# A change to a kernel

A Trainium2 kernel in raw Bass. Each change is traced through the code before it is run; then its result is given, and at the end why.

## The inputs

From the reference program:

~~~python
D_MODEL = 1024
BATCH = 1
SEQ = 512
DEPTH = 2
CTX_LEN = 256
GRID_W = 64
N_EVEN = (DEPTH + 1) // 2
N_ODD = DEPTH // 2
SSD_HEADS = 16
SSD_HEAD_DIM = 64
SSD_WIDTH = SSD_HEADS * SSD_HEAD_DIM
SSD_GROUPS = 2
SSD_STATE = 128
SSD_CHUNK = 128
CONV_K = 5
CONV_CH = SSD_WIDTH + 2 * SSD_GROUPS * SSD_STATE
GLA_HEADS = 4
GLA_KEY_DIM = 128
GLA_VAL_DIM = 256
GLA_K = GLA_HEADS * GLA_KEY_DIM
GLA_V = GLA_HEADS * GLA_VAL_DIM
GLA_RANK = 16
GLA_GATE_NORMALIZER = 16.0
GLA_CHUNK = 64
E_SPLITS = (SSD_WIDTH, CONV_CH, 2 * SSD_HEADS, GLA_K, GLA_K, GLA_V, GLA_V, 2 * GLA_RANK)
E_IN = SSD_WIDTH + CONV_CH + 2 * SSD_HEADS + 2 * GLA_K + 2 * GLA_V + 2 * GLA_RANK
E_MIX = SSD_WIDTH + GLA_V
ATT_HEADS = 16
ATT_KV_HEADS = 4
ATT_GROUP = ATT_HEADS // ATT_KV_HEADS
ATT_HEAD_DIM = 128
ATT_W = ATT_HEADS * ATT_HEAD_DIM
ATT_KV_W = ATT_KV_HEADS * ATT_HEAD_DIM
WINDOW = 128
ATT_BLOCK = 128
ROPE_BASE = 10000.0
ROPE_FREQS = ATT_HEAD_DIM // 4
O_IN = 2 * ATT_KV_W + 2 * ATT_W
def setup_inputs(seed: int = 0) -> dict:
    key = jax.random.key(seed)
    keys = list(jax.random.split(key, 32))
    f32 = jnp.float32
    def normal(shape, s):
        return jax.random.normal(keys.pop(), shape, f32) * s
    def gain(shape):
        return 1.0 + normal(shape, 0.02)
    E, O, D = N_EVEN, N_ODD, D_MODEL
    dt0 = jnp.exp(jax.random.uniform(keys.pop(), (E, 2, SSD_HEADS), f32, math.log(1e-3), math.log(1e-1)))
    a_log = jnp.log(jax.random.uniform(keys.pop(), (E, 2, SSD_HEADS), f32, 1.0, 16.0))
    return {
        'x': normal((BATCH, SEQ, D), 1.0),
        'c': normal((BATCH, D), 1.0),
        'ctx': normal((BATCH, CTX_LEN, D), 1.0),
        'c_ctx': normal((D,), 1.0),
        'e_norm': gain((E, D)),
        'e_mod_w': normal((E, D, 3 * D), 0.5 * D ** -0.5),
        'e_mod_b': normal((E, 3 * D), 0.02),
        'e_w_in': normal((E, D, E_IN), D ** -0.5),
        'e_conv_w': normal((E, CONV_K, CONV_CH), CONV_K ** -0.5),
        'e_conv_b': normal((E, CONV_CH), 0.02),
        'e_dt_bias': dt0 + jnp.log(-jnp.expm1(-dt0)),
        'e_a_log': a_log,
        'e_d_skip': gain((E, SSD_HEADS)),
        'e_ssd_norm': gain((E, SSD_WIDTH)),
        'e_gla_gate_w': normal((E, 2, GLA_RANK, GLA_K), GLA_RANK ** -0.5),
        'e_gla_gate_b': normal((E, 2, GLA_K), 0.1),
        'e_gla_norm': gain((E, GLA_V)),
        'e_w_out': normal((E, E_MIX, D), E_MIX ** -0.5),
        'o_norm': gain((O, D)),
        'o_mod_w': normal((O, D, 3 * D), 0.5 * D ** -0.5),
        'o_mod_b': normal((O, 3 * D), 0.02),
        'o_w_in': normal((O, D, O_IN), D ** -0.5),
        'o_q_norm': gain((O, ATT_HEAD_DIM)),
        'o_k_norm': gain((O, ATT_HEAD_DIM)),
        'o_sink': normal((O, ATT_HEADS), 0.5),
        'o_w_out': normal((O, ATT_W, D), ATT_W ** -0.5),
    }
def setup_inputs(seed=0):
    import zlib
    import numpy as np
    out = dict(_drawn_inputs(seed))
    spreads = {}
    factors = {'e_norm': 7.033,
     'e_conv_b': 8.0,
     'e_d_skip': 8.0,
     'e_ssd_norm': 8.0,
     'e_gla_gate_w': 2.702,
     'e_gla_gate_b': 8.0,
     'e_gla_norm': 8.0,
     'o_norm': 8.0,
     'o_mod_b': 8.0,
     'o_q_norm': 8.0,
     'o_k_norm': 8.0,
     'o_sink': 8.0}
    for name, (base, spread) in spreads.items():
        noise = np.random.default_rng([zlib.crc32(name.encode()), seed]).standard_normal(out[name].shape)
        drawn = base * np.exp(spread * noise) if base else spread * noise
        out[name] = jnp.asarray(drawn.astype(out[name].dtype))
    for name, factor in factors.items():
        out[name] = (out[name] * factor).astype(out[name].dtype)
    return out
~~~

## The kernel

This version passes the check below. Parts that the changes do not touch are left out, as marked.

~~~python
import concourse.bass as bass
from concourse import mybir
from contextlib import ExitStack
P = 128
DM = 1024
KT = DM // P
CTX, LAT = 256, 512
TOK = CTX + LAT
TT, CT = TOK // P, CTX // P
LT = TT - CT
SH, SD, SG, SN = 16, 64, 2, 128
SW = SH * SD
# ... lines 13 to 15 left out
GH, GK, GV, RANK = 4, 128, 256, 16
HALF = 64
AH, AKV, AD = 16, 4, 128
# ... lines 19 to 24 stand in the diff
E_Z = 0
E_XBC = E_Z + SW
E_DT = E_XBC + XB * P
E_Q = E_DT + 2 * SH
E_K = E_Q + GH * GK
E_V = E_K + GH * GK
E_G = E_V + GH * GV
# ... lines 32 to 37 left out
def even_odd_layers(nc, x, c, ctx_in, c_ctx, e_norm, e_mod_w, e_mod_b, e_w_in, e_conv_w, e_conv_b, e_dt_bias,
# ... lines 39 to 45 left out
    def sem(name):
        return es.enter_context(nc.semaphore(name))
    def spread(ap, axis, n):
        a = ap.unsqueeze(axis)
        shape = list(a.shape)
        shape[axis] = n
# ... lines 52 to 59 stand in the diff
        strict = [cst[:, C_GT:C_GT + P], cst[:, C_LT:C_LT + P]]
        ones = cst[:, C_ONE:C_ONE + P]
        chunk_ok = [cst[:, C_GF:C_GF + P], cst[:, C_GB:C_GB + P]]
        scan_keep = cst[:, C_SCAN:C_SCAN + NB]
# ... lines 64 to 73 left out
        gate_o = sb("gate_o", [P, DM])
        tail = sb("tail", [P, 3328])
# ... lines 76 to 81 stand in the diff
        y = slab(2)
        xs = slab(3)
        yT_ssd = arena[:, 3 * SLAB:4 * SLAB].rearrange("p (t k c) -> p t k c", t=TT, k=KT)
        bcT = arena[:, 4 * SLAB:4 * SLAB + 4 * TOK].rearrange("p (c t) -> p c t", c=4)
        b_tok = arena[:, 4 * SLAB + 3072:4 * SLAB + 4608].rearrange("p (t n) -> p t n", t=TT)
# ... lines 87 to 90 left out
        s5 = 5 * SLAB
# ... lines 92 to 99 left out
        junk = arena[:, 4 * SLAB:4 * SLAB + DM]
        w_small = tail[:, 0:512].rearrange("p (k n) -> p k n", k=KT)
        norm_bc = tail[:, 768:1792]
        lr_tok = tail[:, 512:704].rearrange("p (t n) -> p t n", t=TT)
        gate_w = tail[0:32, 1792:2816].rearrange("p (d n) -> p d n", d=2)
# ... lines 105 to 111 stand in the diff
        og = slab(0)
        S_gla = arena[:, s5:s5 + 2048].rearrange("p (d h e) -> p d h e", d=2, h=GH)
        def five(i):
            return arena[:, s5 + 2048 + 512 * i:s5 + 2560 + 512 * i]
# ... lines 116 to 120 left out
        gcs, gx = five(6), five(7)
        gl = tail[:, 2816:3328]
        grow, kk = spare[:, 0:512], spare[:, 512:1024]
        gshrink, ku = gate_o[:, 0:512], gate_o[:, 512:1024]
        mrow = tail[:, 1280:1792]
# ... lines 126 to 132 stand in the diff
        tables = arena[:, 3 * SLAB + 16384:6 * SLAB].rearrange("p (a t n) -> p a t n", a=4, t=LT)
        kT = arena[:, SLAB:SLAB + AKV * TOK].rearrange("p (h t) -> p h t", h=AKV)
        va = arena[:, SLAB + 3072:2 * SLAB].rearrange("p (t n) -> p t n", t=TT)
        amask = arena[:, 0:M_COLS]
        s2 = 2 * SLAB
        prob = [arena[:, s2 + 640 * i:s2 + 640 * (i + 1)] for i in (0, 1)]
        probT = [arena[:, s2 + 1280 + 640 * i:s2 + 1920 + 640 * i].rearrange("p (b q) -> p b q", b=5) for i in (0, 1)]
        ogate = [arena[:, s2 + 2560 + 512 * i:s2 + 3072 + 512 * i] for i in (0, 1)]
        ftmp = [arena[:, s2 + 3584 + 512 * i:s2 + 4096 + 512 * i] for i in (0, 1)]
        rp = [[tail[:, 2048 * b + 512 * i:2048 * b + 512 * (i + 1)] for i in range(4 if b == 0 else 2)] for b in (0, 1)]
        rp[1] += [spare[:, 0:512], spare[:, 512:1024]]
        qk_gain = sb("qk_gain", [P, 2, AD])
# ... lines 145 to 158 stand in the diff
        MB = 6
# ... lines 160 to 171 stand in the diff
        jobs += [("xbc", cc, part) for cc in range(XB) for part in (0, 1)]
        jobs += [("z", n, t) for n in range(2) for t in range(TT)]
# ... lines 174 to 182 stand in the diff
        BY_DVE, BY_ACT = {"sm", "v", "va"}, {"xbc", "z", "qk", "g", "sg"}
        def emptied(j):
            d = jobs[j][0] in BY_DVE
            return d, sum(jobs[i][0] in (BY_DVE if d else BY_ACT) for i in range(j + 1))
        ropes = [j for j in range(len(jobs)) if jobs[j][0] in ("k", "q")]
        mod_mm = [sem("mod_mm_e"), sem("mod_mm_o")]
        proj_mm = sem("proj_mm")
        eo_mm, eo_w = sem("eo_mm"), sem("eo_w")
        oo_mm, oo_w = sem("oo_mm"), sem("oo_w")
        used = {}
        for l in (0, 1):
# ... lines 194 to 205 stand in the diff
        x_in = [sem(f"x_in{t}") for t in range(TT)]
        x1_in = [sem(f"x1_in{t}") for t in range(TT)]
        tab_in, mask_in, gain_in = sem("tab_in"), sem("mask_in"), sem("gain_in")
        gw_zero, conv_zero, S_zero = sem("gw_zero"), sem("conv_zero"), sem("S_zero")
        vec_T, vec_c, silu_done = sem("vec_T"), sem("vec_copied"), sem("silu_done")
        mod_done = [sem("mod_done_e"), sem("mod_done_o")]
        mod_row, mod_tr, mod_add = sem("mod_row"), sem("mod_tr"), sem("mod_add")
        late_mods = [(0, b) for b in range(4, MB)] + [(1, b) for b in range(MB)]
        rstd_in, xn_done, ht_tr, ht_done = ([sem(f"{n}{l}") for l in (0, 1)] for n in ("rstd_in", "xn_done", "ht_tr", "ht_done"))
        proj_dve, proj_act = sem("proj_dve"), sem("proj_act")
        lr_tr, lr_done = sem("lr_tr"), sem("lr_done")
        conv_done, xbc_done = sem("conv_done"), sem("xbc_done")
        xs_tr, xs_done, b_done = sem("xs_tr"), sem("xs_done"), sem("b_done")
        dtraw, soft_in, ea_done, dta_done, y_init = (sem(n) for n in ("dtraw", "soft_in", "ea_done", "dta_done", "y_init"))
        cb_mm, d_mm, yo_mm, u_mm, yd_mm = (sem(n) for n in ("cb_mm", "d_mm", "yo_mm", "u_mm", "yd_mm"))
        ex_done, cbm_done, rd_done, dec_done, a_done = (sem(n) for n in ("ex_done", "cbm_done", "rd_done", "dec_done", "a_done"))
        xw_done, sscale, s_new, tmp_done, y_added = (sem(n) for n in ("xw_done", "s_scaled", "s_new", "tmp_done", "y_added"))
        yz_done, ssd_rstd, yn_done, yT_tr, yT_done = (sem(n) for n in ("yz_done", "ssd_rstd", "yn_done", "yT_tr", "yT_done"))
        g_zero = sem("gla_zero")
        lg_mm, lg_x, lg_sp, cs_done, e1_done, qd_done = (sem(n) for n in ("lg_mm", "lg_x", "lg_sp", "cs_done", "e1_done", "qd_done"))
        e2_done, ki_done, at_mm, am_done = (sem(n) for n in ("e2_done", "ki_done", "at_mm", "am_done"))
        ku_done, ku_tr, kut_done = (sem(n) for n in ("ku_done", "ku_tr", "kut_done"))
        inter_mm, gu_mm, gs_new, o_added = (sem(n) for n in ("inter_mm", "gla_u_mm", "gla_s_new", "o_added"))
        g_rstd, gn_done, gg_done, gT_tr, gT_done = (sem(n) for n in ("gla_rstd", "gla_normed", "gla_gated", "gT_tr", "gT_done"))
        gr_mm, gr_done = sem("gate_row_mm"), sem("gate_row_done")
        eo_done = sem("eo_done")
        gain_done, rk_rstd, rk_t0, rk_b, rk_a, rk_r, rk_tr, rk_done = (sem(n) for n in (
            "tables_done", "rk_rstd", "rk_t0", "rk_b", "rk_a", "rk_r", "rk_tr", "rk_done"))
        sink_done = sem("sink_done")
        s_mm, mx_done, p_done, p_tr, pt_a, pt_d, pv_mm = (sem(n) for n in ("s_mm", "mx_done", "p_done", "p_tr", "pt_act", "pt_dve", "pv_mm"))
# ... lines 236 to 241 stand in the diff
                n[0] += 1
                ins.then_inc(own, 1)
                eng.wait_ge(own, n[0])
            return do
        block = es.enter_context(nc.Block())
# ... lines 247 to 264 stand in the diff
                load(n)
            sp.wait_ge(ht_tr[1], 2 * KT)
            sp.wait_ge(xn_done[1], TT)
            sp.dma_start(amask, masks).then_inc(mask_in, 16)
            for n in range(oin_ch[2][0], len(chunks)):
                load(n)
            for n in range(2):
                for t in range(LT):
                    sp.wait_ge(fin_done, n * LT + t + 1)
                    sp.dma_start(out[0, P * t:P * (t + 1), NB * n:NB * (n + 1)],
                                 x1[:, CT + t, NB * n:NB * (n + 1)]).then_inc(out_done, 16)
            sp.wait_ge(out_done, 16 * 2 * LT)
        @block.gpsimd
        def _(pool):
            do = step(pool, pool_own)
# ... lines 280 to 301 left out
            for u in range(4 * TT + 1):
                if u < 4 * TT:
# ... lines 304 to 313 left out
                    pool.tensor_tensor(xw[u % 2].rearrange("p (h e) -> p h e", h=8), xdt[u % 2].rearrange("p (h e) -> p h e", h=8),
                                       spread(ex[:, 16 + 8 * g:24 + 8 * g], 2, SD), ALU.mult).then_inc(xw_done, 1)
                if u >= 1:
# ... lines 317 to 322 left out
                    if v >= 4:
                        pool.wait_ge(s_new, v - 3)
                    pool.tensor_tensor(Sg, Sg, spread(ex[:, 32 + 8 * g:40 + 8 * g], 2, SD), ALU.mult).then_inc(sscale, 1)
                    pool.wait_ge(tmp_done, v + 1)
                    if v >= 2:
# ... lines 328 to 338 stand in the diff
            def keys(i):
                d, t = i % 2, ORDER[i % 2][i // 2]
# ... lines 341 to 344 left out
                pool.tensor_tensor(heads4(kk), kT_g[:, :, P * t:P * (t + 1)], heads4(gshrink), ALU.mult).then_inc(ki_done, 1)
# ... lines 346 to 348 left out
                pool.tensor_tensor(ku.rearrange("p (h n) -> p h n", n=HALF), kk.rearrange("p (h n) -> p h n", n=HALF),
                                   spread(grow.rearrange("p (h n) -> p h n", n=HALF)[:, :, end], 2, HALF), ALU.mult).then_inc(ku_done, 1)
# ... lines 351 to 366 left out
            for r, j in enumerate(ropes):
                kind, n, t = jobs[j]
                t0, A, B, R = rp[r % 2]
# ... lines 370 to 390 left out
        def _(act):
            do = step(act, act_own)
            act.dma_start(cst[:, :], consts).then_inc(cst_in, 16)
            for r0, n, src in ((0, 8, c[0, :]), (8, 8, c_ctx[:]), (16, 8, e_norm[0, :]), (24, 24, e_mod_b[0, :]),
                               (48, 60, e_conv_w[0, :, :]), (108, 12, e_conv_b[0, :]), (120, 8, e_gla_gate_b[0, :, :])):
                src = src.rearrange("(r p) -> r p", p=P) if len(src.shape) == 1 else src.rearrange("k (r p) -> (k r) p", p=P)
# ... lines 397 to 399 left out
            for t in range(TT):
                src = ctx_in[0, P * t:P * (t + 1), :] if t < CT else x[0, P * (t - CT):P * (t - CT + 1), :]
                act.dma_start(xs[:, t, :], src).then_inc(x_in[t], 16)
            for c0, src in ((0, e_dt_bias[0, :, :].rearrange("a b -> (a b)")), (32, e_a_log[0, :, :].rearrange("a b -> (a b)")),
                            (64, e_d_skip[0, :]), (80, o_sink[0, :])):
                act.dma_start(bc_small[:, c0:c0 + src.shape[0]], src.partition_broadcast(P)).then_inc(bc_in, 16)
            act.wait_ge(vec_c, 1)
            act.activation(silu_c[:, :], banks(3)[:, 0:16], ACT.Silu).then_inc(silu_done, 1)
            def inv_rms(ss, width):
                do(act.activation(ss, ss, ACT.Copy, scale=1.0 / width, bias=EPS))
                do(act.activation(ss, ss, ACT.Ln))
                return act.activation(ss, ss, ACT.Exp, scale=-0.5)
            def token_rstd(l):
                src = (xs, x1)[l]
                ss = small[:, 96:96 + TT]
                for t in range(TT):
# ... lines 416 to 423 stand in the diff
                act.wait_ge(mod_mm[l], b + 1)
                if n >= 1:
                    act.wait_ge(mod_tr, n)
# ... lines 427 to 432 stand in the diff
                bank = banks(j % 2)
                if kind == "xbc":
# ... lines 435 to 439 left out
                    ins = act.activation(raw[n % 2][:, o0:o0 + w], bank[:, 0:w], ACT.Copy)
                elif kind == "z":
                    ins = act.activation(zs[:, t, NB * n:NB * (n + 1)], bank, ACT.Silu)
                elif kind == "qk":
                    o0, w = (0, CTX) if t == 0 else (CTX, LAT)
# ... lines 445 to 451 stand in the diff
            def conv_silu(cc):
                act.wait_ge(conv_done, cc + 1)
                dst = xT[:, cc, :] if cc < 8 else bcT[:, cc - 8, :]
                act.activation(dst[:, 0:CTX], cacc[cc % 2][:, 0:CTX], ACT.Silu)
                act.activation(dst[:, CTX:TOK], cacc[cc % 2][:, CTX + 2:TOK + 2], ACT.Silu).then_inc(xbc_done, 1)
            j = TT
            act.wait_ge(ht_tr[0], 2 * KT)
# ... lines 459 to 475 left out
            for t in range(TT):
                act.wait_ge(xs_tr, t + 1)
                act.activation(xs[:, t, :], banks(2 + 3 * (t % 2), 2), ACT.Copy).then_inc(xs_done, 1)
            for u in range(4 * TT):
                s, g = u // 2, u % 2
                if g == 0:
                    d = s % 2
                    act.wait_ge(cb_mm, s + 1)
                    if s >= 2:
# ... lines 485 to 494 stand in the diff
                for g in range(SG):
# ... lines 496 to 501 stand in the diff
                for t in range(TT):
                    act.wait_ge(tr, t + 1)
# ... lines 504 to 509 stand in the diff
            act.preload_act_table_set("natural_log_exp_and_others")
            act.wait_ge(a_done, 4 * TT)
            act.wait_ge(yd_mm, 4 * TT)
# ... lines 513 to 533 left out
            def tile_rstd(n):
                t = FIN[n]
                ss = small[:, 116 + GH * t:116 + GH * (t + 1)]
# ... lines 537 to 546 left out
            for i in range(2 * TT):
# ... lines 548 to 553 left out
                if i + 2 < 2 * TT:
                    exps(i + 2)
# ... lines 556 to 569 stand in the diff
                act.wait_ge(proj_mm, j + 1)
                if r >= 2:
                    act.wait_ge(rk_t0, r - 1)
                for h in range(4):
                    do(act.activation(vecs[:, 0:AD], banks(j % 2)[:, AD * h:AD * (h + 1)], ACT.Square, accum_out=ss[:, h:h + 1]))
                inv_rms(ss, AD).then_inc(rk_rstd, 1)
            def rope_T(r):
                kind, n, t = jobs[ropes[r]]
                act.wait_ge(rk_tr, r + 1)
                src = heads4(banks(2 + r % 2))
# ... lines 580 to 594 left out
            def probs(a):
# ... lines 596 to 600 left out
                act.activation(prob[a % 2][:, 0:nk], prob[a % 2][:, 0:nk], ACT.Exp, scale=-1.0, bias=small[:, 160 + h:161 + h],
                               accum_out=small[:, 176 + h:177 + h]).then_inc(p_done, 1)
# ... lines 603 to 627 left out
        def _(dve):
            do = step(dve, dve_own)
# ... lines 630 to 641 left out
            def normalise(l):
                dve.wait_ge(rstd_in[l], 1)
                src, dst = ((xs, xs), (x1, xn1))[l]
# ... lines 645 to 647 left out
                for q in range(2 * KT):
                    kt, s = q % KT, q // KT
                    t0, n = (CT, LT) if s == 0 else (0, CT)
# ... lines 651 to 665 left out
            for cc in range(XB):
# ... lines 667 to 670 left out
                for k in range(CONV_K):
                    w = vecs[:, V_CW + XB * k + cc:V_CW + XB * k + cc + 1]
                    src = raw[cc % 2][:, k:k + TOK + 2]
# ... lines 674 to 688 left out
            def decay_rhs(u):
# ... lines 690 to 693 left out
                dve.tensor_tensor(RD[u % 2], spread(dta[:, t, SH * d + 8 * g:SH * d + 8 * g + 8], 2, P), spread(incl[d], 1, 8),
                                  ALU.mult).then_inc(rd_done, 1)
            def mask_cb(s):
                dve.wait_ge(cb_mm, s + 1)
                dve.wait_ge(ex_done, s + 1)
                if s >= 2:
                    dve.wait_ge(a_done, 2 * (s - 1))
# ... lines 701 to 705 left out
            for u in range(4 * TT):
# ... lines 707 to 712 stand in the diff
                dve.wait_ge(cbm_done, s + 1)
                dve.tensor_tensor(Edec[u % 2], Edec[u % 2], spread(cbm[:, d, g, :], 1, 8), ALU.mult).then_inc(a_done, 1)
# ... lines 715 to 718 left out
                if u >= 1:
                    dve.wait_ge(y_added, u)
                do(dve.tensor_tensor(ytmp.rearrange("p (h e) -> p h e", h=8), banks(5).rearrange("p (h e) -> p h e", h=8),
                                     spread(ex[:, 8 * g:8 * g + 8], 2, SD), ALU.mult))
                dve.wait_ge(yd_mm, u + 1)
                dve.tensor_tensor(ytmp, ytmp, banks(4), ALU.add).then_inc(tmp_done, 1)
                dve.wait_ge(u_mm, u + 1)
# ... lines 726 to 731 stand in the diff
                dve.tensor_tensor(y[:, t, :], y[:, t, :], zs[:, t, :], ALU.mult).then_inc(yz_done, 1)
            dve.wait_ge(ssd_rstd, 1)
            dve.wait_ge(nb_in, 16)
            dve.wait_ge(yz_done, TT)
            for t in range(TT):
                for g in range(SG):
                    yg = y[:, t, GW * g:GW * (g + 1)]
# ... lines 739 to 749 stand in the diff
                if i >= 1:
                    dve.wait_ge(cs_done, i)
                dve.tensor_tensor(heads4(gx), heads4(banks(1)), spread(vecs[:, V_GB + 4 * d:V_GB + 4 * d + 4], 2, P), ALU.add).then_inc(lg_x, 1)
            def decays(i):
# ... lines 754 to 760 left out
                dve.tensor_tensor_scan(o_, scan_keep, i_, 0.0, ALU.mult, ALU.add).then_inc(cs_done, 1)
# ... lines 762 to 775 left out
            def states(i, a):
                d = i % 2
                half = a if d == 0 else 1 - a
# ... lines 779 to 809 left out
            for i in range(2 * TT):
# ... lines 811 to 829 left out
                states(i, 1)
                if i + 1 == len(late_mods):
# ... lines 832 to 850 stand in the diff
            for a in range(4):
                qk = a % 2
                g3 = spread(qk_gain[:, qk, :], 1, LT)
                sc = -float(AD) ** -0.5 if qk == 0 else 1.0
                dve.scalar_tensor_tensor(tables[:, a, :, :], tables[:, a, :, :], sc, g3, ALU.mult, ALU.mult).then_inc(gain_done, 1)
            dve.tensor_scalar(sink, sink, -1.0, None, ALU.mult).then_inc(sink_done, 1)
            dve.wait_ge(gain_done, 4)
            r = 0
            for j in range(JOBS_E, len(jobs)):
                kind, n, t = jobs[j]
                if kind == "va":
                    dve.wait_ge(proj_mm, j + 1)
                    dve.tensor_copy(va[:, t, :], banks(j % 2)).then_inc(proj_dve, 1)
                elif kind in ("k", "q"):
                    t0, A, B, R = rp[r % 2]
# ... lines 866 to 868 left out
                    ss = small[:, 140 + 4 * (r % 2):144 + 4 * (r % 2)]
# ... lines 870 to 883 left out
            def row_min(a):
# ... lines 885 to 890 left out
                dve.tensor_tensor_reduce(out=prob[a % 2][:, 0:nk], in0=banks(2 + 2 * (a % 2), 2)[:, 0:nk], in1=m, scale=1.0,
                                         scalar=sink[:, h:h + 1], op0=ALU.add, op1=ALU.min,
                                         accum_out=small[:, 160 + h:161 + h]).then_inc(mx_done, 1)
            for a in range(NA + 2):
# ... lines 895 to 912 left out
                if a >= 2 and (a - 2) % GRP == GRP - 1:
# ... lines 914 to 923 left out
                    dve.tensor_tensor(heads4(ogate[G % 2]), heads4(banks(0)), spread(dk, 2, AD), ALU.mult).then_inc(on_done, 1)
            dve.wait_ge(gr_done, 3)
            for n in range(2):
                for t in range(LT):
                    q = n * LT + t
                    dve.wait_ge(oo_mm, q + 1)
                    f = ftmp[q % 2]
                    do(dve.tensor_tensor(f, banks(q), gate_o[:, NB * n:NB * (n + 1)], ALU.mult))
                    xp = x1[:, CT + t, NB * n:NB * (n + 1)]
                    dve.tensor_tensor(xp, xp, f, ALU.add).then_inc(fin_done, 1)
        @block.tensor
# ... lines 935 to 942 stand in the diff
            pe.transpose(banks(3)[:, P:P + 32], vrow2, ident[0:32, 0:32]).then_inc(vec_T, 1)
            def modulation(l, b, bank):
                w = [arrived(n) for n in mod_ch[l][b]]
                for k in range(KT):
# ... lines 947 to 953 left out
            def transpose_h(l):
                src = (xs, xn1)[l]
                pe.wait_ge(xn_done[l], TT)
                for q in range(2 * KT):
                    kt, s = q % KT, q // KT
                    t0, n = (CT, LT) if s == 0 else (0, CT)
# ... lines 960 to 975 left out
            pe.wait_ge(ht_done[0], 2 * KT)
            pe.wait_ge(wsm_in, 32)
            def free_bank(j):
                if j >= 2:
                    d, n = emptied(j - 2)
                    pe.wait_ge(proj_dve if d else proj_act, n)
            def token_job(j, l, ch):
                t = jobs[j][2]
# ... lines 984 to 989 stand in the diff
                t0, n = (0, CT) if part == 0 else (CT, LT)
                for k in range(KT):
                    ins = mm(banks(j % 2)[:, 0:n * P], w[k // KH][:, k % KH, P * m:P * (m + 1)], hT[0][:, t0:t0 + n, k, :],
                             start=(k == 0), stop=(k == KT - 1))
                ins.then_inc(proj_mm, 1)
            j = 0
            for t in range(TT):
# ... lines 997 to 999 left out
                ins.then_inc(proj_mm, 1)
                j += 1
            while j < JOBS_SSD:
                kind, n, t = jobs[j]
# ... lines 1004 to 1052 left out
            for u in range(4 * TT):
# ... lines 1054 to 1069 left out
                ins.then_inc(yd_mm, 1)
            while j < JOBS_E:
                kind, n, t = jobs[j]
                if j == JOBS_QK:
                    for tt in range(TT):
# ... lines 1075 to 1079 left out
                        for k in range(KT):
                            ins = pe.transpose(banks(2 + 2 * (tt % 2), 2)[:, P * k:P * (k + 1)], y[:, tt, P * k:P * (k + 1)], ident)
# ... lines 1082 to 1094 stand in the diff
                    pe.wait_ge(lg_x, i)
                for h in range(GH):
                    ins = mm(banks(1)[:, P * h:P * (h + 1)], gate_w[:, d, GK * h:GK * (h + 1)], lrT[:, P * t:P * (t + 1)], start=True, stop=True)
# ... lines 1098 to 1122 left out
            def gla_chunk(i, a):
                d, t = i % 2, ORDER[i % 2][i // 2]
                half = a if d == 0 else 1 - a
# ... lines 1126 to 1130 left out
                for h in range(GH):
                    ins = mm(o3[r0:r0 + HALF, h, :], qdec[d][:, h, r0:r0 + HALF], S_gla[:, d, h, :], start=False, stop=True,
                             skip_group_check=True)
# ... lines 1134 to 1178 left out
            for q in range(3):
                l, s = (0, q) if q < 2 else (1, 0)
                if q < 2:
                    pe.wait_ge(gT_done, TT - 1 + q)
                else:
                    pe.wait_ge(gr_done, 1)
                for k in range(KT):
# ... lines 1186 to 1204 stand in the diff
                pe.wait_ge(rk_r, r + 1)
                if r >= 2:
                    pe.wait_ge(rk_done, r - 1)
                R = rp[r % 2][3]
# ... lines 1209 to 1211 left out
            first = JOBS_E
            for j in range(JOBS_E, len(jobs)):
                kind, n, t = jobs[j]
# ... lines 1215 to 1226 left out
            def scores(a):
                t, h = a // AH, a % AH
                kv = h // GRP
                lo, hi = max(t - 1, 0), min(t + 1, LT - 1)
                k0 = CTX + P * lo
# ... lines 1232 to 1248 left out
            for a in range(NA + 1):
                if a + 1 < NA:
                    scores(a + 1)
                if a >= 1:
# ... lines 1253 to 1255 left out
                    lo, hi = max(t - 1, 0), min(t + 1, LT - 1)
# ... lines 1257 to 1287 left out
def constants():
# ... lines 1289 to 1297 left out
    before = np.where(b >= a, 0, -NEG).astype(np.float32)
    after = np.where(b <= a, 0, -NEG).astype(np.float32)
    masks = np.concatenate([zero, zero, zero, after, zero, zero, before, zero, after], axis=1)
    grid, freqs, base = 64, AD // 4, 10000.0
# ... lines 1302 to 1308 left out
    ss = np.stack([sin, -sin], axis=2).reshape(LAT, AD)
# ... lines 1310 to 1313 left out
def kernel(**inputs):
# ... lines 1315 to 1320 left out
    for name in _INS + list(extra):
        a = np.ascontiguousarray(extra[name] if name in extra else inputs[name])
        arrays[f"in_{name}"] = a
        args.append(nc.dram_tensor(f"in_{name}", a.shape, mybir.dt.from_np(a.dtype), kind="ExternalInput").ap())
    args.append(nc.dram_tensor("out_x", (1, LAT, DM), mybir.dt.float32, kind="ExternalOutput").ap())
# ... lines 1326 to 1328 left out
~~~

## The check

Each version is built for the chip and then run in the instruction-level simulator with its race detector on. The run must end, and the outputs must be finite and agree with the reference within bounds. A version can fail by a data race, a semaphore race, a deadlock, NaN or inf, wrong values, a read of memory that it has not written, or a refusal by the build. The simulator fills memory that was never written with NaN and refuses most reads of bytes that still belong to an earlier tile.

## Change 1, to the kernel above

~~~diff
--- before.py
+++ after.py
@@ -19,6 +19,7 @@
 GRP = AH // AKV
 NB = 512
 KH = 4
+HB = 256
 SLOTS = 4
 EPS = 1e-6
 NEG = -1e30
@@ -52,8 +53,12 @@
         return a.broadcast_to(shape)
     with es:
         SLAB = TT * DM
+        f32r = mybir.dt.float32r
+        base = (nc.sbuf_base + 31) // 32 * 32
         arena = sb("arena", [P, 6 * SLAB])
         ring = sb("ring", [P, SLOTS, KH, NB])
+        slab_r = [nc.alloc_sbuf_tensor_at(f"slab_parts{i}", [P, SLAB], f32r, offset=base + 4 * SLAB * i) for i in range(6)]
+        ring_r = nc.alloc_sbuf_tensor_at("ring_parts", [P, SLOTS, KT, HB], f32r, offset=base + 4 * 6 * SLAB)
         cst = sb("cst", [P, C_COLS])
         ident = cst[:, C_ID:C_ID + P]
         incl = [cst[:, C_LE:C_LE + P], cst[:, C_GE:C_GE + P]]
@@ -76,6 +81,11 @@
         spare = sb("spare", [P, 1024])
         def slab(i, n=TT, w=DM):
             return arena[:, i * SLAB:i * SLAB + n * w].rearrange("p (n w) -> p n w", n=n)
+        def parts(i):
+            return slab_r[i][:, :].rearrange("p (t k c) -> p t k c", t=TT, k=KT)
+        h_hi, h_lo = parts(5), parts(0)
+        ys_hi, ys_lo = parts(2), parts(3)
+        yg_hi, yg_lo = parts(5), parts(1)
         hT = [arena[:, s * SLAB:(s + 1) * SLAB].rearrange("p (t k c) -> p t k c", t=TT, k=KT) for s in (0, 2)]
         zs = slab(1)
         xT = arena[:, 2 * SLAB:2 * SLAB + 8 * TOK].rearrange("p (c t) -> p c t", c=8)
@@ -105,7 +115,6 @@
         cbm = tail[:, 2816:3328].rearrange("p (d g n) -> p d g n", d=2, g=2)
         lrT = tail[0:32, 0:TOK]
         vv = slab(1)
-        yT_gla = arena[:, 1 * SLAB:2 * SLAB].rearrange("p (t k c) -> p t k c", t=TT, k=KT)
         gs = slab(2)
         qT_g = arena[:, 4 * SLAB:4 * SLAB + 4 * TOK].rearrange("p (c t) -> p c t", c=4)
         kT_g = arena[:, 4 * SLAB + 4 * TOK:5 * SLAB].rearrange("p (c t) -> p c t", c=4)
@@ -126,7 +135,8 @@
         sq_junk = dtv.rearrange("p t n -> p (t n)").bitcast(mybir.dt.bfloat16)[:, 0:GV]
         x1 = slab(0)
         gate_e = arena[:, 4 * SLAB:4 * SLAB + 2 * DM].rearrange("p (s n) -> p s n", s=2)
-        etmp = [five(0), five(1)]
+        etmp = [arena[:, 4 * SLAB + 2048 + HB * i:4 * SLAB + 2048 + HB * (i + 1)] for i in (0, 1)]
+        junk_o = arena[:, 4 * SLAB + 3072:4 * SLAB + 3072 + DM]
         xn1 = slab(3)
         qT = arena[:, 3 * SLAB:3 * SLAB + 8192].rearrange("p (t h c) -> p t h c", t=LT, h=AH)
         sg = arena[:, 3 * SLAB + 8192:3 * SLAB + 16384].rearrange("p (t n) -> p t n", t=LT)
@@ -145,14 +155,27 @@
         ps = es.enter_context(nc.psum_tensor("ps", [P, 8, NB], f32))
         def banks(b, n=1):
             return ps[:, b:b + n, :].rearrange("p b n -> p (b n)")
-        def halves(w, c0):
-            return [w[0, KH * P * k:KH * P * (k + 1), c0:c0 + NB].rearrange("(j p) n -> p j n", p=P)
-                    for k in range(w.shape[1] // (KH * P))]
-        chunks = []
+        def eo_out(n, t):
+            return ps[:, 3 * (n % 2) + t // 2, HB * (t % 2):HB * (t % 2 + 1)]
+        chunks, slot_of, arrivals, before, split = [], [], [], [], []
+        owner, loads = [None] * SLOTS, [0] * SLOTS
+        def add_chunk(src, slot, two):
+            n = len(chunks)
+            chunks.append(src)
+            slot_of.append(slot)
+            loads[slot] += 1
+            arrivals.append(loads[slot])
+            before.append((owner[slot], owner[slot + 2] if two else None))
+            split.append(two)
+            owner[slot] = n
+            if two:
+                owner[slot + 2] = n
+            return n
         def plan(w, c0):
-            first = len(chunks)
-            chunks.extend(halves(w, c0))
-            return list(range(first, len(chunks)))
+            return [add_chunk(w[0, KH * P * k:KH * P * (k + 1), c0:c0 + NB].rearrange("(j p) n -> p j n", p=P),
+                              len(chunks) % SLOTS, False) for k in range(w.shape[1] // (KH * P))]
+        def plan_split(w, c0, k0=0):
+            return add_chunk(w[0, P * k0:P * (k0 + KT), c0:c0 + HB].rearrange("(j p) n -> p j n", p=P), sum(split) % 2, True)
         complete = [max(i for i in range(2 * TT) if ORDER[i % 2][i // 2] == t) for t in range(TT)]
         FIN = sorted(range(TT), key=lambda t: complete[t])
         norm_at = {9: [0], 10: [1, 2], 11: [3]}
@@ -160,12 +183,12 @@
         mod_ch = [[plan(e_mod_w, NB * b) for b in range(4)], []]
         xbc_ch = [plan(e_w_in, E_XBC + NB * b) for b in range(XB // 4)]
         z_ch = [plan(e_w_in, E_Z + NB * b) for b in range(2)]
-        qk_ch = [plan(e_w_in, E_Q), plan(e_w_in, E_K)]
-        v_ch = [plan(e_w_in, E_V + NB * b) for b in range(2)]
-        g_ch = [plan(e_w_in, E_G + NB * b) for b in range(2)]
+        qk_ch = [plan_split(e_w_in, E_Q + HB * b) for b in range(4)]
+        v_ch = [plan_split(e_w_in, E_V + HB * b) for b in range(4)]
+        g_ch = [plan_split(e_w_in, E_G + HB * b) for b in range(4)]
         mod_ch[0] += [plan(e_mod_w, NB * b) for b in range(4, MB)]
         mod_ch[1] += [plan(o_mod_w, NB * b) for b in range(MB)]
-        eo_ch = [plan(e_w_out, NB * n) for n in range(2)]
+        eo_ch = [plan_split(e_w_out, HB * (q // 2), KT * (q % 2)) for q in range(8)]
         oin_ch = [plan(o_w_in, NB * b) for b in range(10)]
         oo_ch = [plan(o_w_out, NB * n) for n in range(2)]
         jobs = [("sm", 0, t) for t in range(TT)]
@@ -174,9 +197,16 @@
         JOBS_SSD = len(jobs)
         jobs += [("qk", cc, part) for cc in range(2 * GH) for part in (0, 1)]
         JOBS_QK = len(jobs)
-        jobs += [("v", n, t) for n in range(2) for t in range(TT)]
-        jobs += [("g", n, t) for n in range(2) for t in range(TT)]
+        jobs += [("v", n, t) for n in range(4) for t in range(TT)]
+        JOBS_V = len(jobs)
+        jobs += [("g", n, t) for n in range(4) for t in range(TT)]
         JOBS_E = len(jobs)
+        late = qk_ch + v_ch + g_ch
+        first_job = {}
+        for jj in range(JOBS_SSD, JOBS_E):
+            kind, n, t = jobs[jj]
+            first_job.setdefault({"qk": qk_ch[n // 2 % 4], "v": v_ch[n % 4], "g": g_ch[n % 4]}[kind], jj)
+        ready_at = {first_job[late[q - 1]] + (2 if q <= 4 else 3): late[q] for q in range(2, len(late))}
         jobs += [("k", 0, t) for t in range(TT)] + [("va", 1, t) for t in range(TT)]
         jobs += [("q", 2 + n, t) for n in range(4) for t in range(CT, TT)]
         jobs += [("sg", 6 + n, t) for n in range(4) for t in range(CT, TT)]
@@ -194,12 +224,18 @@
             for b, ch in enumerate(mod_ch[l]):
                 used.update({n: (mod_mm[l], b + 1) for n in ch})
         for jj, (kind, n, t) in enumerate(jobs):
-            ch = {"sm": [], "xbc": xbc_ch[n // 4 % 3], "z": z_ch[n % 2], "qk": qk_ch[n // GH % 2], "v": v_ch[n % 2], "g": g_ch[n % 2]}.get(kind, oin_ch[n % 10])
+            ch = {"sm": [], "xbc": xbc_ch[n // 4 % 3], "z": z_ch[n % 2], "qk": [qk_ch[n // 2 % 4]], "v": [v_ch[n % 4]],
+                  "g": [g_ch[n % 4]]}.get(kind, oin_ch[n % 10])
             used.update({m: (proj_mm, jj + 1) for m in ch})
         for n in range(2):
             for q in range(3):
-                used[eo_ch[n][q]], used[oo_ch[n][q]] = (eo_w, 3 * n + q + 1), (oo_w, 3 * n + q + 1)
-            used[eo_ch[n][3]], used[oo_ch[n][3]] = (eo_mm, TT * (n + 1)), (oo_mm, LT * (n + 1))
+                used[oo_ch[n][q]] = (oo_w, 3 * n + q + 1)
+            used[oo_ch[n][3]] = (oo_mm, LT * (n + 1))
+        for q in range(8):
+            used[eo_ch[q]] = (eo_w, q // 2 + 1) if q % 2 == 0 else (eo_mm, q // 2 + 1)
+        w_hi, w_lo = sem("w_hi"), sem("w_lo")
+        h_hi_done, h_lo_done, ys_hi_done, ys_lo_done, gT_hi_done = (sem(n) for n in (
+            "h_hi_done", "h_lo_done", "ys_hi_done", "ys_lo_done", "gT_hi_done"))
         ring_full = [sem(f"ring_full{i}") for i in range(SLOTS)]
         cst_in, vec_in, bc_in, wsm_in, gw_in, nb_in, nb2_in = [sem(n) for n in (
             "cst_in", "vec_in", "bc_in", "wsm_in", "gw_in", "ssd_norm_in", "gla_norm_in")]
@@ -236,6 +272,17 @@
         dk_done, ek_done, on_done, og_done, ot_tr, ot_done = (sem(n) for n in ("dk_done", "ek_done", "on_done", "og_done", "ot_tr", "ot_done"))
         fin_done, out_done = sem("fin_done"), sem("out_done")
         dve_own, act_own, pool_own = sem("dve_own"), sem("act_own"), sem("pool_own")
+        def part_hi(eng, op, n):
+            eng.wait_ge(ring_full[slot_of[n]], 16 * arrivals[n])
+            if before[n][1] is not None:
+                eng.wait_ge(*used[before[n][1]])
+            a = ring[:, slot_of[n], :, :].rearrange("p j n -> p (j n)")
+            op(ring_r[:, slot_of[n] + 2, :, :].rearrange("p j n -> p (j n)"), a).then_inc(w_hi, 1)
+        def part_lo(eng, n):
+            eng.wait_ge(w_hi, sum(split[:n]) + 1)
+            a, lo, hi = (r[:, q, :, :].rearrange("p j n -> p (j n)") for r, q in (
+                (ring, slot_of[n]), (ring_r, slot_of[n]), (ring_r, slot_of[n] + 2)))
+            eng.tensor_tensor(lo, a, hi.bitcast(f32), ALU.subtract).then_inc(w_lo, 1)
         def step(eng, own):
             n = [0]
             def do(ins):
@@ -247,18 +294,21 @@
         @block.sync
         def _(sp):
             def load(n):
-                if n >= SLOTS:
-                    sp.wait_ge(*used[n - SLOTS])
-                sp.dma_start(ring[:, n % SLOTS, :, :], chunks[n]).then_inc(ring_full[n % SLOTS], 16)
-            for n in range(eo_ch[0][0]):
+                if before[n][0] is not None:
+                    sp.wait_ge(*used[before[n][0]])
+                place = ring[:, slot_of[n], :, :]
+                if split[n]:
+                    place = place.rearrange("p j (s n) -> p (j s) n", n=HB)
+                sp.dma_start(place, chunks[n]).then_inc(ring_full[slot_of[n]], 16)
+            for n in range(eo_ch[0]):
                 load(n)
             sp.wait_ge(gT_tr, TT)
             for t in range(TT):
                 src = ctx_in[0, P * t:P * (t + 1), :] if t < CT else x[0, P * (t - CT):P * (t - CT + 1), :]
                 sp.dma_start(x1[:, t, :], src).then_inc(x1_in[t], 16)
-            for n in range(eo_ch[0][0], oin_ch[0][0]):
+            for n in range(eo_ch[0], oin_ch[0][0]):
                 load(n)
-            sp.wait_ge(eo_done, 2 * TT)
+            sp.wait_ge(eo_done, 4 * TT)
             for a in range(4):
                 sp.dma_start(tables[:, a, :, :], rope[a // 2, :, :].rearrange("(t p) n -> p t n", p=P)).then_inc(tab_in, 16)
             for n in range(oin_ch[0][0], oin_ch[2][0]):
@@ -328,11 +378,8 @@
                         pool.wait_ge(y_added, v - 1)
                     yg = y[:, t, GW * g:GW * (g + 1)]
                     pool.tensor_tensor(yg, yg, ytmp, ALU.add).then_inc(y_added, 1)
-            pool.wait_ge(s_new, 4 * TT)
-            pool.wait_ge(y_added, 4 * TT)
+            pool.wait_ge(proj_mm, JOBS_E)
             pool.memset(arena[:, s5:s5 + 2048], 0.0).then_inc(g_zero, 1)
-            pool.wait_ge(a_done, 4 * TT)
-            pool.wait_ge(yd_mm, 4 * TT)
             pool.memset(arena[:, s5 + 2048:s5 + 3072], 0.0).then_inc(g_zero, 1)
             pool.wait_ge(proj_act, emptied(JOBS_QK - 1)[1])
             pool.wait_ge(u_mm, 4 * TT)
@@ -416,8 +463,8 @@
                     if l == 0:
                         act.wait_ge(x_in[t], 16)
                     else:
-                        act.wait_ge(eo_done, TT + t + 1)
-                    do(act.activation(junk if l == 0 else arena[:, s5 + 3072:s5 + 4096], src[:, t, :], ACT.Square, accum_out=ss[:, t:t + 1]))
+                        act.wait_ge(eo_done, 3 * TT + t + 1)
+                    do(act.activation((junk, junk_o)[l], src[:, t, :], ACT.Square, accum_out=ss[:, t:t + 1]))
                 inv_rms(ss, DM).then_inc(rstd_in[l], 1)
             token_rstd(0)
             def mod_rows(n, l, b, bank):
@@ -427,6 +474,8 @@
                 act.activation(mrow[0:2, :], banks(bank)[0:2, :], ACT.Copy).then_inc(mod_row, 1)
             for b in range(4):
                 mod_rows(b, 0, b, b % 2)
+            def hi_of(out_, in_):
+                return act.activation(out_, in_, ACT.Copy)
             def proj_evac(j):
                 kind, n, t = jobs[j]
                 act.wait_ge(proj_mm, j + 1)
@@ -445,7 +494,7 @@
                     dst = (qT_g if n < GH else kT_g)[:, n % GH, o0:o0 + w]
                     ins = act.activation(dst, bank[:, 0:w], ACT.Copy, scale=float(GK) ** -0.5 if n < GH else 1.0)
                 elif kind == "g":
-                    ins = act.activation(gs[:, t, NB * n:NB * (n + 1)], bank, ACT.Silu)
+                    ins = act.activation(gs[:, t, HB * n:HB * (n + 1)], bank[:, 0:HB], ACT.Silu)
                 else:
                     ins = act.activation(sg[:, t - CT, NB * (n - 6):NB * (n - 5)], bank, ACT.Silu)
                 ins.then_inc(proj_act, 1)
@@ -485,10 +534,17 @@
                         act.wait_ge(y_added, 2 * (s - 1))
                         act.wait_ge(sscale, 2 * (s - 1))
                     act.activation(small[:, 48 * d:48 * d + 48], banks(7)[:, 48 * d:48 * d + 48], ACT.Exp).then_inc(ex_done, 1)
+                if u in (14, 16):
+                    part_hi(act, hi_of, late[(u - 14) // 2])
                 act.wait_ge(d_mm, u + 1)
                 if u >= 2:
                     act.wait_ge(yd_mm, u - 1)
                 act.activation(Edec[u % 2].rearrange("p h i -> p (h i)"), banks(2, 2), ACT.Exp).then_inc(dec_done, 1)
+            act.wait_ge(s_new, 4 * TT)
+            act.wait_ge(a_done, 4 * TT)
+            act.wait_ge(yd_mm, 4 * TT)
+            for t in range(TT):
+                act.activation(h_hi[:, t, :, :], hT[0][:, t, :, :], ACT.Copy).then_inc(h_hi_done, 1)
             ss = small[:, 104:104 + 2 * TT]
             for t in range(TT):
                 act.wait_ge(yz_done, t + 1)
@@ -496,6 +552,8 @@
                     do(act.activation(junk[:, 0:GW], y[:, t, GW * g:GW * (g + 1)], ACT.Square, accum_out=ss[:, 2 * t + g:2 * t + g + 1]))
             inv_rms(ss, GW).then_inc(ssd_rstd, 1)
             while j < JOBS_QK:
+                if j in ready_at:
+                    part_hi(act, hi_of, ready_at[j])
                 proj_evac(j)
                 j += 1
             def out_T(dst, tr, done):
@@ -504,6 +562,8 @@
                     act.activation(dst[:, t, :, :].rearrange("p k c -> p (k c)"), banks(2 + 2 * (t % 2), 2), ACT.Copy).then_inc(done, 1)
             out_T(yT_ssd, yT_tr, yT_done)
             while j < JOBS_E:
+                if j in ready_at:
+                    part_hi(act, hi_of, ready_at[j])
                 if jobs[j][0] == "g":
                     proj_evac(j)
                 j += 1
@@ -556,14 +616,20 @@
                 for n in range(TT):
                     if complete[FIN[n]] == i - 1:
                         tile_rstd(n)
+                if i in (8, 9):
+                    part_hi(act, hi_of, eo_ch[i - 8])
             tile_rstd(TT - 1)
             for n, t in enumerate(FIN):
+                act.wait_ge(gg_done, n + 1)
+                act.activation(ys_hi[:, t, :, :], yT_ssd[:, t, :, :], ACT.Copy).then_inc(ys_hi_done, 1)
                 act.wait_ge(gT_tr, n + 1)
-                act.activation(yT_gla[:, t, :, :].rearrange("p k c -> p (k c)"), banks(2 + 2 * (n % 2), 2), ACT.Copy).then_inc(gT_done, 1)
+                act.activation(yg_hi[:, t, :, :].rearrange("p k c -> p (k c)"), banks(2 + 2 * (n % 2), 2), ACT.Copy).then_inc(gT_hi_done, 1)
             for q in range(3):
                 act.wait_ge(gr_mm, q + 1)
                 dst = gate_e[:, q, :] if q < 2 else gate_o[:, :]
                 act.activation(dst, banks(2 + 2 * (q % 2), 2), ACT.Copy).then_inc(gr_done, 1)
+            for q in range(2, 8):
+                part_hi(act, hi_of, eo_ch[q])
             token_rstd(1)
             def rope_rstd(r, j):
                 ss = small[:, 140 + 4 * (r % 2):144 + 4 * (r % 2)]
@@ -707,6 +773,8 @@
                 s, g = u // 2, u % 2
                 d = s % 2
                 ex = small[:, 48 * d:48 * d + 48]
+                if u in (15, 17):
+                    part_lo(dve, late[(u - 15) // 2])
                 if u + 1 < 4 * TT:
                     decay_rhs(u + 1)
                 dve.wait_ge(dec_done, u + 1)
@@ -726,6 +794,9 @@
                 dve.wait_ge(sscale, u + 1)
                 Sg = S_ssd[:, d, GW * g:GW * (g + 1)]
                 dve.tensor_tensor(Sg, Sg, banks(6), ALU.add).then_inc(s_new, 1)
+            for t in range(TT):
+                dve.wait_ge(h_hi_done, t + 1)
+                dve.tensor_tensor(h_lo[:, t, :, :], hT[0][:, t, :, :], h_hi[:, t, :, :].bitcast(f32), ALU.subtract).then_inc(h_lo_done, 1)
             dve.wait_ge(y_added, 4 * TT)
             dve.wait_ge(proj_act, emptied(JOBS_SSD - 1)[1])
             for t in range(TT):
@@ -739,11 +810,13 @@
                     ins = dve.scalar_tensor_tensor(yg, yg, small[:, 104 + 2 * t + g:105 + 2 * t + g], norm_bc[:, GW * g:GW * (g + 1)],
                                                    ALU.mult, ALU.mult)
                 ins.then_inc(yn_done, 1)
-            for j in range(JOBS_QK, JOBS_E):
+            for j in range(JOBS_SSD, JOBS_E):
                 kind, n, t = jobs[j]
+                if j in ready_at:
+                    part_lo(dve, ready_at[j])
                 if kind == "v":
                     dve.wait_ge(proj_mm, j + 1)
-                    dve.tensor_copy(vv[:, t, NB * n:NB * (n + 1)], banks(j % 2)).then_inc(proj_dve, 1)
+                    dve.tensor_copy(vv[:, t, HB * n:HB * (n + 1)], banks(j % 2)[:, 0:HB]).then_inc(proj_dve, 1)
             def log_gates(i):
                 d = i % 2
                 dve.wait_ge(lg_mm, i + 1)
@@ -832,19 +905,32 @@
                     scale_gain(1, 4 + len(late_mods))
                 for n in norm_at.get(i, []):
                     norm_tile(n)
+                if i in (9, 10):
+                    part_lo(dve, eo_ch[i - 9])
             for n in range(sum(len(v) for v in norm_at.values()), TT):
                 norm_tile(n)
+            for n, t in enumerate(FIN):
+                dve.wait_ge(ys_hi_done, n + 1)
+                dve.tensor_tensor(ys_lo[:, t, :, :], yT_ssd[:, t, :, :], ys_hi[:, t, :, :].bitcast(f32), ALU.subtract).then_inc(ys_lo_done, 1)
+                dve.wait_ge(gT_hi_done, n + 1)
+                dve.tensor_tensor(yg_lo[:, t, :, :].rearrange("p k c -> p (k c)"), banks(2 + 2 * (n % 2), 2),
+                                  yg_hi[:, t, :, :].rearrange("p k c -> p (k c)").bitcast(f32), ALU.subtract).then_inc(gT_done, 1)
+            part_lo(dve, eo_ch[2])
             dve.wait_ge(gr_done, 2)
-            for n in range(2):
+            for n in range(4):
+                dve.wait_ge(eo_mm, n + 1)
                 for t in range(TT):
-                    dve.wait_ge(eo_mm, n * TT + t + 1)
                     e = etmp[t % 2]
-                    do(dve.tensor_tensor(e, banks(t), gate_e[:, 1 if t < CT else 0, NB * n:NB * (n + 1)], ALU.mult))
+                    do(dve.tensor_tensor(e, eo_out(n, t), gate_e[:, 1 if t < CT else 0, HB * n:HB * (n + 1)], ALU.mult))
                     if n == 0:
                         dve.wait_ge(x1_in[t], 16)
-                    xp = x1[:, t, NB * n:NB * (n + 1)]
+                    xp = x1[:, t, HB * n:HB * (n + 1)]
                     dve.tensor_tensor(xp, xp, e, ALU.add).then_inc(eo_done, 1)
-            dve.wait_ge(eo_done, 2 * TT)
+                if n < 3:
+                    part_lo(dve, eo_ch[2 * n + 3])
+                if n < 2:
+                    part_lo(dve, eo_ch[2 * n + 4])
+            dve.wait_ge(eo_done, 4 * TT)
             normalise(1)
             dve.wait_ge(tab_in, 64)
             dve.wait_ge(gain_in, 32)
@@ -935,8 +1021,11 @@
         def _(pe):
             mm = pe.matmul
             def arrived(n):
-                pe.wait_ge(ring_full[n % SLOTS], 16 * (n // SLOTS + 1))
-                return ring[:, n % SLOTS, :, :]
+                pe.wait_ge(ring_full[slot_of[n]], 16 * arrivals[n])
+                return ring[:, slot_of[n], :, :]
+            def ready(n):
+                pe.wait_ge(w_lo, sum(split[:n]) + 1)
+                return ring_r[:, slot_of[n] + 2, :, :], ring_r[:, slot_of[n], :, :]
             pe.wait_ge(cst_in, 16)
             pe.wait_ge(vec_in, 16 * 9)
             pe.transpose(banks(3)[:, 0:P], vrow1, ident)
@@ -984,6 +1073,22 @@
                 w = [arrived(n) for n in ch]
                 for k in range(KT):
                     ins = mm(banks(j % 2), hT[l][:, t, k, :], w[k // KH][:, k % KH, :], start=(k == 0), stop=(k == KT - 1))
+                ins.then_inc(proj_mm, 1)
+            def token_parts(j, n):
+                t = jobs[j][2]
+                hi, lo = ready(n)
+                for k in range(KT):
+                    for q, (a, w) in enumerate(((h_hi, hi), (h_hi, lo), (h_lo, hi))):
+                        ins = mm(banks(j % 2)[:, 0:HB], a[:, t, k, :], w[:, k, :], start=(k == 0 and q == 0), stop=(k == KT - 1 and q == 2))
+                ins.then_inc(proj_mm, 1)
+            def feature_parts(j, n, m, part):
+                hi, lo = ready(n)
+                t0, nt = (0, CT) if part == 0 else (CT, LT)
+                pe.wait_ge(h_lo_done, t0 + nt)
+                for k in range(KT):
+                    for q, (w, a) in enumerate(((hi, h_hi), (lo, h_hi), (hi, h_lo))):
+                        ins = mm(banks(j % 2)[:, 0:nt * P], w[:, k, P * m:P * (m + 1)], a[:, t0:t0 + nt, k, :],
+                                 start=(k == 0 and q == 0), stop=(k == KT - 1 and q == 2))
                 ins.then_inc(proj_mm, 1)
             def feature_job(j, ch, m, part):
                 w = [arrived(n) for n in ch]
@@ -1082,13 +1187,13 @@
                         ins.then_inc(yT_tr, 1)
                 free_bank(j)
                 if kind == "qk":
-                    feature_job(j, qk_ch[n // GH], n % GH, t)
+                    feature_parts(j, qk_ch[n // 2], n % 2, t)
                 else:
-                    token_job(j, 0, (v_ch if kind == "v" else g_ch)[n])
+                    token_parts(j, (v_ch if kind == "v" else g_ch)[n])
                 j += 1
             pe.wait_ge(yT_done, TT)
             pe.wait_ge(proj_act, emptied(JOBS_E - 1)[1])
-            pe.wait_ge(proj_dve, emptied(JOBS_E - 1 - TT * 2)[1])
+            pe.wait_ge(proj_dve, emptied(JOBS_V - 1)[1])
             def gla_logits(i):
                 d, t = i % 2, ORDER[i % 2][i // 2]
                 if i >= 1:
@@ -1186,19 +1291,19 @@
                     ins = mm(banks(2 + 2 * (q % 2), 2)[:, P * k:P * (k + 1)], spread(mod[l][:, 16 + k, s], 1, P), ident, start=True, stop=True)
                 ins.then_inc(gr_mm, 1)
             pe.wait_ge(gr_done, 3)
-            for n in range(2):
-                for q, ch in enumerate(eo_ch[n]):
-                    w = arrived(ch)
-                    src = yT_ssd if q < 2 else yT_gla
+            pe.wait_ge(ys_lo_done, TT)
+            pe.wait_ge(gT_done, TT)
+            for n in range(4):
+                if n >= 2:
+                    pe.wait_ge(eo_done, TT * (n - 1))
+                for half, (a_hi, a_lo) in enumerate(((ys_hi, ys_lo), (yg_hi, yg_lo))):
+                    hi, lo = ready(eo_ch[2 * n + half])
                     for t in range(TT):
-                        if n == 1 and q == 0:
-                            pe.wait_ge(eo_done, t + 1)
-                        for k in range(KH):
-                            ins = mm(banks(t), src[:, t, KH * (q % 2) + k, :], w[:, k, :], start=(q == 0 and k == 0), stop=(q == 3 and k == KH - 1))
-                        if q == 3:
-                            ins.then_inc(eo_mm, 1)
-                    if q < 3:
-                        ins.then_inc(eo_w, 1)
+                        for k in range(KT):
+                            for q, (a, w) in enumerate(((a_hi, hi), (a_hi, lo), (a_lo, hi))):
+                                ins = mm(eo_out(n, t), a[:, t, k, :], w[:, k, :], start=(half + k + q == 0 and t % 2 == 0),
+                                         stop=(half == 1 and k == KT - 1 and q == 2), skip_group_check=True)
+                    ins.then_inc((eo_w, eo_mm)[half], 1)
             transpose_h(1)
             pe.wait_ge(ht_done[1], 2 * KT)
             def rope_transpose(r):
~~~

### Trace

1. Hunks in diff order.
- `HB = 256`. `slab_r` and `ring_r` are float32r views over arena and ring.
- `h_hi`, `h_lo`, `ys_*` and `yg_*` sit on slabs 5, 0, 2, 3, 5, 1. `yT_gla` goes. `etmp` and `junk_o` move into slab 4.
- `add_chunk` adds slot tables. A split chunk lands in slot 0 or 1 and its high part goes to slot+2.
- qk, v, g and eo weights become split chunks of 256 columns; `ready_at` schedules the splitting of `late[2]` and later ones of qk, v and g.
- `used` is rebuilt. New semaphores: `w_hi`, `w_lo`, `h_hi_done`, `h_lo_done`, `ys_hi_done`, `ys_lo_done`, `gT_hi_done`.
- SP loads use `before`, `slot_of` and `eo_ch[0]`.
- Pool's pre-memset waits become `proj_mm >= JOBS_E`.
- ACT gains `part_hi` calls and the h, ys and yg high copies. DVE gains `part_lo` calls and the low subtractions.
- PE gains `ready`, `token_parts`, `feature_parts` and a three-product eo loop on banks 0-5.

2. Sizes. SLAB = 6*1024 = 6144 floats = 24,576 B, and `4 * SLAB * i` steps exactly that. The ring slot holds KH*NB = 2048 floats and `ring_r` holds KT*HB = 2048, so slots coincide. No bytes are added. The new operands are SBUF or PSUM for ACT, DVE and PE, with no PSUM operand on Pool. `yg_lo` has one PSUM input and one SBUF input, within the Trainium skill's PSUM rule of at most one PSUM tensor input for a VectorE instruction.

3. Chunk numbers. Mod 0-7, xbc 8-13 and z 14-17 use slot n%4. Split chunks 18-29 alternate slots 0 and 1. Mod chunks 30-45 return to n%4 (30 in slot 2, 45 in slot 1). eo chunks are 46-53, with 46 in slot 0 because `sum(split) % 2` = 12 % 2 = 0. Then `before[46]` = (44, 42).

4. Are arrivals per slot right? Slot 0 receives 0, 4, 8, 12, 16 (5 loads), then 18, 20, 22, 24, 26, 28 (11), then 32, 36, 40, 44 (15), then 46 as the 16th. `arrivals.append(loads[slot])` counts the same, so chunk 46 is awaited at `ring_full[0] >= 256`. A load waits on the previous owner's `used`, so two loads of one slot are not in flight together.

5. First split chunks. At u=14 ACT runs `part_hi` for 18: it needs slot 0 loaded (after `used[16]`, a z job) and `used[14]`, also a z job; both precede the SSD loop on PE. DVE runs `part_lo` at u=15 after `w_hi >= 1`. Closes.

6. Projection phase, could it stall? `late[2]` is split before job SSD+6; its load needs `used[18]`, proj_mm SSD+4, which PE reaches with evacuations already issued. `late[5]` falls at QK+3; its load needs proj_mm SSD+16. `late[6]` at QK+9 needs proj_mm QK+6, which needs `late[5]`'s low part, issued by DVE at QK+3. `late[9]` at V+3 needs proj_mm V. ACT and DVE take them in `split` order, so `w_hi` and `w_lo` counts match. No cycle here.

7. `h_hi` overwrites slab 5 after `s_new`, `a_done` and `yd_mm` reach 4*TT. Removed from Pool are those same waits plus `y_added`; Pool's memset now waits on `proj_mm >= JOBS_E`, after PE's last read of `h_hi`. Is `ytmp` in slab 5, where Pool's last read would be unordered with `h_hi`? Its definition is among the lines left out, so this stays unproved. `h_lo` subtracts over `hT[0]` in place after `h_hi_done >= t+1`, and PE waits `h_lo_done` 2 or 6. Those reads are ordered.

8. The eo chunks. ACT, inside `for i in range(2 * TT)`, runs `if i in (8, 9): part_hi(act, hi_of, eo_ch[i - 8])`. At i=8 that is chunk 46, and `part_hi` begins with `eng.wait_ge(ring_full[slot_of[n]], 16 * arrivals[n])`, that is 256 on `ring_full[0]`. When does SP issue the load of 46?

9. SP runs `for n in range(eo_ch[0]): load(n)`. With `eo_ch[0]` now the integer 46, this covers 0 to 45. Next is `sp.wait_ge(gT_tr, TT)`, then six x1 loads, and only then `for n in range(eo_ch[0], oin_ch[0][0])`, whose first load is 46. Before that wait slot 0 has had 15 loads, so `ring_full[0]` stands at 240. Nothing else increments it.

10. Can `gT_tr` reach 6 with ACT held at i=8? In ACT's own loop `if i + 2 < 2 * TT: exps(i + 2)` gives exps(10) at i=8 before the block, but exps(11) comes at i=9. The last tile is complete at i=11, since every step 0..11 belongs to some tile. Its `tile_rstd(TT - 1)` stands after the loop, because the in-loop test `complete[FIN[n]] == i - 1` reaches only 10. DVE's normalisation of that tile uses this rstd, and the gated result feeds the sixth transpose.

11. Does that rest on hidden PE lines? The transposes alternate between `banks(2 + 2 * (n % 2), 2)`, two pairs for six tiles, and each pair is emptied by ACT's `yg_hi` copy and by DVE after it, all placed after ACT's loop. A schedule in which PE produced all six transposes first would overwrite unread banks and use tiles not yet normalised. Several printed links therefore run through ACT past i=8.

12. The cycle: ACT at i=8 waits on ring_full[0] = 256; SP's load of 46 waits on gT_tr = 6; the sixth transpose waits on ACT's work after i=8. The previous code had no ACT wait on eo weights in this loop; only PE read them, after the gate rows. So the SP placement was harmless before and is fatal now. DVE likewise reaches `part_lo(dve, eo_ch[0])` at i=9 and waits on `w_hi` = 13, which stays at 12.

13. Remaining places. `ys_hi` over `gs` is ordered by `gg_done`; `ys_lo` by `ys_hi_done`. Act's write of `yg_hi` over `S_gla` depends on hidden `states` lines, but lies behind the stall. In the eo loop two token tiles share a bank, and `start` is given only at the even tile's first matmul, so the odd tile's first write finds its bits clear, as the skill's PSUM page allows for disjoint columns.

14. Weighing. The SP/ACT cycle holds on every schedule. The possible `ytmp` overlap comes earlier in time but is unsupported by any printed line. The forecast is a deadlock in the GLA loop, with ACT stopped at i=8.

Verdict before the run: it deadlocks (chance of passing: 3 in 100).

### Result

The version deadlocked.

~~~text
DeadlockException: Deadlock detected!
simulate(): machine quiescent with 6 timeline(s) still parked — deadlock:
  Core 0: SP waits for PE, PE waits for DVE, DVE waits for ACT, ACT waits for SP.
  Core 0: SP is stuck at I-148 (DMACopy, kernel.py:308): gT_tr (Sem214) is 0 and must be >= 6. PE I-8174 (Matmult, kernel.py:1282) would add 1, but comes 64 instructions after I-8092, where PE is stuck; 5 more instructions would add to it.
  Core 0: PE is stuck at I-8092 (EventSemaphore, just before kernel.py:1227): o_added (Sem210) is 9 and must be >= 10. DVE I-3647 (TensorTensor, kernel.py:899) would add 1, but comes 7 instructions after I-3637, where DVE is stuck; 2 more instructions would add to it.
  Core 0: DVE is stuck at I-3637 (EventSemaphore, just before kernel.py:830): lg_sp (Sem196) is 11 and must be >= 12. ACT I-1584 (Activation, kernel.py:581) would add 1, but comes 5 instructions after I-1576, where ACT is stuck.
  Core 0: ACT is stuck at I-1576 (EventSemaphore, just before kernel.py:478): ring_full0 (Sem114) is 240 and must be >= 256. SP I-155 (DMACopy, kernel.py:302) would add 16, but comes 6 instructions after I-148, where SP is stuck; 10 more instructions would add to it.
  Core 0: PL is stuck at I-634 (TensorTensor, kernel.py:402): gla_normed (Sem212) is 0 and must be >= 1. DVE I-3661 (TensorScalarPtr, kernel.py:872) would add 1, but comes 17 instructions after I-3637, where DVE is stuck; 5 more instructions would add to it.
~~~

## Trying a fix

Steps 8 to 12 found this fault. ACT's `ring_full0` at 240 of 256 is chunk 46's missing load, which SP (I-155) issues behind its stuck `gT_tr` wait; PE's `o_added` and DVE's `lg_sp` close the ring. Chunk 47, awaited at i=9, needs the same move.

~~~diff
--- before.py
+++ after.py
@@ -301,5 +301,5 @@
                     place = place.rearrange("p j (s n) -> p (j s) n", n=HB)
                 sp.dma_start(place, chunks[n]).then_inc(ring_full[slot_of[n]], 16)
-            for n in range(eo_ch[0]):
+            for n in range(eo_ch[2]):
                 load(n)
             sp.wait_ge(gT_tr, TT)
@@ -307,5 +307,5 @@
                 src = ctx_in[0, P * t:P * (t + 1), :] if t < CT else x[0, P * (t - CT):P * (t - CT + 1), :]
                 sp.dma_start(x1[:, t, :], src).then_inc(x1_in[t], 16)
-            for n in range(eo_ch[0], oin_ch[0][0]):
+            for n in range(eo_ch[2], oin_ch[0][0]):
                 load(n)
             sp.wait_ge(eo_done, 4 * TT)
~~~

Loads 46 and 47 wait only for chunks 44 and 45, the last modulation, so ACT passes i=8 and 9. Chunk 48 needs `eo_w` 1 and stays behind `gT_tr`; the later splits close in order. The risk is a race the deadlock hid: ACT writes `yg_hi` over `S_gla`, while DVE's last `states` call is ordered before it only by left-out lines. A pass is more likely than not. Chance of passing: 72 in 100.

The patched version passed the check.

The run confirms that loading chunks 46 and 47 before the `gT_tr` wait removes the deadlock; the patched version was not run on a chip. The patch cures the fault. It adds no wait and keeps every part of the change. The forecast's race, a guess at left-out lines, was not reported. That clears it for the simulator's check only. The printed code shows no other place to mend.

## Why change 1 failed

The deciding rule shows in the message: a queue held at a wait issues nothing behind it. The Trainium skill's hang page lists unsatisfiable semaphore waits as a cause of hangs, so a chip would likely hang too (not run). Before the change PE alone waited for these weights, after the transposes that SP's wait counts, so the late load held up nothing that SP needed.

The trace in hindsight. The forecast before the first run was right. Steps 8 to 10 and the cycle that opens step 12 decided it.

Step 6, "which needs `late[5]`'s low part": through DVE's queue, not as a read. `proj_mm` QK+6 is job QK+5, the last of v n=0, which reads `late[4]`; `late[5]` is first read by job QK+6.

Step 12, "DVE likewise reaches `part_lo(dve, eo_ch[0])` at i=9": false. DVE stops earlier, waiting for `lg_sp`.

Steps 10 and 11 leaned on left-out lines for the normalisation and the transposes; the message supplies a shorter chain. Step 7's `ytmp` doubt is settled for the simulator: the patched version keeps those lines and passes.

To carry over. When an engine's read of a loaded chunk is moved earlier in a kernel, check that the queue issuing that load does not first wait on a semaphore that depends on work the reader does after its new wait.
